# A change to a kernel

A Trainium2 kernel in raw Bass. Each change is traced through the code before it is run; then its result is given, and at the end why.

## The inputs

From the reference program:

~~~python
D_MODEL = 1024
BATCH = 1
SEQ = 256
DEPTH = 2
CTX_LEN = 256
GRID_W = 64
CHUNK = GRID_W
D_MIX = D_MODEL
M_W = D_MIX // 2
M_H = 4
M_DH = M_W // M_H
F_W = D_MIX // 4
F_G = 4
C_W = D_MIX // 4
C_G = 4
CONV_K = 31
FFN_HIDDEN = 2816
N_EXPERTS = 8
TOP_K = 2
EPS = 1e-6
N_DENSE = (DEPTH + 1) // 2
N_MOE = DEPTH // 2
O_Q = 0
O_K = O_Q + M_W
O_V = O_K + M_W
O_O = O_V + M_W
O_G = O_O + M_W
O_F = O_G + 4 * M_H
O_CU = O_F + F_W
O_CG = O_CU + C_W
P_IN = O_CG + C_W
kernel_name = "hybrid_mlstm_fourier_conformer_moe_dit"
_drawn_inputs = setup_inputs
def setup_inputs(seed: int = 0) -> dict:
    key = jax.random.key(seed)
    ks = jax.random.split(key, 26)
    D = D_MODEL
    def nrm(k, shape, s):
        return jax.random.normal(k, shape, jnp.float32) * s
    f_bias = jnp.linspace(3.0, 6.0, M_H, dtype=jnp.float32)
    b_gate = jnp.concatenate([
        nrm(ks[9], (DEPTH, M_H), 0.1),
        f_bias + nrm(ks[10], (DEPTH, M_H), 0.1),
        nrm(ks[11], (DEPTH, M_H), 0.1),
        f_bias + nrm(ks[12], (DEPTH, M_H), 0.1)], axis=-1)
    return {
        "x": nrm(ks[0], (BATCH, SEQ, D), 1.0),
        "c": nrm(ks[1], (BATCH, D), 1.0),
        "ctx": nrm(ks[2], (BATCH, CTX_LEN, D), 1.0),
        "c_ctx": nrm(ks[3], (D,), 1.0),
        "norm1_g": 1.0 + nrm(ks[4], (DEPTH, D), 0.02),
        "norm2_g": 1.0 + nrm(ks[5], (DEPTH, D), 0.02),
        "w_mod": nrm(ks[6], (DEPTH, D, 6 * D), 0.5 * D ** -0.5),
        "b_mod": nrm(ks[7], (DEPTH, 6 * D), 0.02),
        "w_in": nrm(ks[8], (DEPTH, D, P_IN), D ** -0.5),
        "b_gate": b_gate,
        "mlstm_norm_g": 1.0 + nrm(ks[13], (DEPTH, M_W), 0.02),
        "conv_dw": nrm(ks[14], (DEPTH, CONV_K, C_W), CONV_K ** -0.5),
        "conv_db": nrm(ks[15], (DEPTH, C_W), 0.02),
        "conv_norm_g": 1.0 + nrm(ks[16], (DEPTH, C_W), 0.02),
        "conv_norm_b": nrm(ks[17], (DEPTH, C_W), 0.02),
        "w_out": nrm(ks[18], (DEPTH, D_MIX, D), D_MIX ** -0.5),
        "ffn_w_gate_up": nrm(ks[19], (N_DENSE, D, 2 * FFN_HIDDEN), D ** -0.5),
        "ffn_w_down": nrm(ks[20], (N_DENSE, FFN_HIDDEN, D), FFN_HIDDEN ** -0.5),
        "moe_w_router": nrm(ks[21], (N_MOE, D, N_EXPERTS), D ** -0.5),
        "moe_b_router": nrm(ks[22], (N_MOE, N_EXPERTS), 0.01),
        "moe_w_gate_up": nrm(ks[23], (N_MOE, N_EXPERTS, D, 2 * FFN_HIDDEN), D ** -0.5),
        "moe_w_down": nrm(ks[24], (N_MOE, N_EXPERTS, FFN_HIDDEN, D), FFN_HIDDEN ** -0.5),
        "final_norm_g": 1.0 + nrm(ks[25], (D,), 0.02),
    }
def setup_inputs(seed=0):
    import zlib
    import numpy as np
    out = dict(_drawn_inputs(seed))
    spreads = {}
    factors = {'norm1_g': 3.955,
     'norm2_g': 2.901,
     'mlstm_norm_g': 5.777,
     'conv_db': 5.735,
     'conv_norm_g': 5.35,
     'conv_norm_b': 8.0,
     'moe_b_router': 5.67,
     'final_norm_g': 2.805}
    for name, (base, spread) in spreads.items():
        noise = np.random.default_rng([zlib.crc32(name.encode()), seed]).standard_normal(out[name].shape)
        drawn = base * np.exp(spread * noise) if base else spread * noise
        out[name] = __import__('jax').numpy.asarray(drawn.astype(out[name].dtype))
    for name, factor in factors.items():
        out[name] = (out[name] * factor).astype(out[name].dtype)
    return out
~~~

## The kernel

This version passes the check below. Parts that the changes do not touch are left out, as marked.

~~~python
import concourse.bass as bass
from concourse import mybir
from contextlib import ExitStack
P = 128
D = 1024
KT = D // P
CTX = 256
LAT = 256
TOK = CTX + LAT
NTB = TOK // P
LTB = LAT // P
LAYERS = 2
MW = 512
MH = 4
# ... lines 15 to 20 left out
NE = 8
# ... lines 22 to 26 left out
SPL = 3
# ... lines 28 to 36 left out
C_ID, C_ONE, C_GRP, C_UT, C_IOTA, C_MF, C_MB = [P * i for i in range(7)]
# ... lines 38 to 40 left out
C_EPS = C_BD + 256
# ... lines 42 to 73 left out
def build(nc, x, c, ctx, c_ctx, norm1_g, norm2_g, w_mod, b_mod, w_in, b_gate, mlstm_norm_g, conv_dw, conv_db,
# ... lines 75 to 80 left out
    AX = mybir.AxisListType
    es = ExitStack()
    with es:
# ... lines 84 to 93 left out
        def put(name, shape, dt=f32):
            start = -(-base[0] // 32) * 32
            n = 4
            for d in shape[1:]:
                n *= d
            base[0] = start + n
            return at_byte(name, start, shape, dt)
        xT = put("xT", [P, KT, TOK])
        raw = put("raw", [P, RAW, UNITW])
        wH = put("wH", [P, SPL, UNITW], f32r)
        wL = put("wL", [P, SPL, UNITW], f32r)
        const = put("const", [P, NCONST])
        vec = put("vec", [P, NVEC])
        cond = put("cond", [P, KT, 2])
        mod = put("mod", [P, LAYERS, 48, 2])
        amp = put("amp", [P, LAYERS, 2, KT, 2])
        wr = put("wr", [P, KT, NE])
        rbias = put("rbias", [P, NE])
        gbias = put("gbias", [16, LAYERS])
        acol = put("acol", [P, 2, NTB, 8])
        floorc = put("floorc", [P, 2 * NTB, MH])
        dmax = put("dmax", [P, 8])
# ... lines 116 to 121 stand in the diff
        h_at, l_at = base[0] - 8 * KT * TOK, base[0] - 4 * KT * TOK
        ident = const[:, C_ID:C_ID + P]
        ones = const[:, C_ONE:C_ONE + P]
        grp = const[:, C_GRP:C_GRP + P]
        before = const[:, C_UT:C_UT + P]
        iota = const[:, C_IOTA:C_IOTA + P]
# ... lines 128 to 131 left out
        eps = const[:, C_EPS:C_EPS + 1]
# ... lines 133 to 166 left out
        hlat = u("hlat", 0, [P, KT, LAT], region=l_at)
        hxtok = u("hxtok", 0, [P, LTB, D])
# ... lines 169 to 171 left out
        ysb = u("ysb", 5120, [P, D])
        pick = u("pick", 6144, [P, LTB, P])
        wpick = u("wpick", 6400, [P, LTB, P])
        spread = u("spread", 6656, [P, LAT])
        NITEM = 2 * NE
        slotpos = u("slotpos", 6912, [P, LTB, 24])
        gatecol = u("gatecol", 6960, [P, LTB, 24])
        rt = u("rt", 7008, [P, 160])
        actT = [u(f"actT{x}", 7168 + 2816 * i, [P, NHT, P], f32r) for i, x in enumerate("HL")]
        outsb = u("outsb", 0, [P, LTB, D], region=h_at)
# ... lines 182 to 185 left out
        bank = [es.enter_context(nc.psum_tensor(f"bank{i}", [P, NCOL], f32)) for i in range(8)]
# ... lines 187 to 193 left out
        dve_step = sem("dve_step")
# ... lines 195 to 212 left out
        hh_ready = [[sem(f"hh_ready_{a}{b}") for b in range(2)] for a in range(LAYERS)]
# ... lines 214 to 264 left out
        pos_mm = sem("pos_mm")
        route_ready = sem("route_ready")
        pick_ready = sem("pick_ready")
# ... lines 268 to 278 left out
        spread_ready = sem("spread_ready")
        down_mm = sem("down_mm")
        y_ready = sem("y_ready")
# ... lines 282 to 315 left out
        for layer in range(LAYERS):
# ... lines 317 to 324 left out
        place = {(name, layer, i): n for n, (name, layer, i, _) in enumerate(stream)}
# ... lines 326 to 350 left out
        def mod_place(g, half):
            return place["mod", g // MODC, 2 * (g % MODC) + half]
        mod_bank = bank[4]
        CHUNK0 = GROUPS[1][0]
        def head_unit(layer, t, which):
            return GROUPS[layer + 1][1] - 2 * MH + t, which
# ... lines 357 to 377 left out
        def streams_of(layer, both=False):
# ... lines 379 to 381 left out
        def _(sp):
# ... lines 383 to 397 left out
            with nc.allow_non_contiguous_dma(reason="a few small vectors"):
                sp.dma_start(gbias[:, :], b_gate.rearrange("l r -> r l")).then_inc(small_in, 16)
                sp.dma_start(wr[:, :, :], moe_w_router[0].rearrange("(k p) e -> p k e", p=P)).then_inc(small_in, 16)
                sp.dma_start(rbias[:, :], moe_b_router.to_broadcast([P, NE])).then_inc(small_in, 16)
# ... lines 402 to 415 left out
            sp.wait_ge(route_ready, 1)
# ... lines 417 to 423 left out
            sp.wait_ge(out_stored, 16 * LTB)
        @block.tensor
        def _(pe):
            mm = nc.tensor.matmul
# ... lines 428 to 439 left out
            def mod_half_chunk(g, half):
                group = next(i for i, (a, b) in enumerate(GROUPS) if a <= g < b)
                first, end = GROUPS[group]
                if g == first and half == 0 and group:
                    pe.wait_ge(mod_col, group)
                w = halves(pe, "mod", g // MODC, 2 * (g % MODC) + half)
                at = ROWS - 4 - 4 * (g - first)
                for j in range(4):
                    k = 4 * half + j
                    for m in range(2):
                        last = mm(mod_bank[0:ROWS, :], condz[:, k, at:at + ROWS], w[m][:, j, :],
                                  start=g == first and k == 0 and m == 0, stop=g == end - 1 and k == KT - 1 and m == 1)
                last.then_inc(mod_mm if half else mod_half, 1)
            def mod_chunk(layer, g):
                if layer == 0:
                    mod_half_chunk(g, 0)
                    mod_half_chunk(g, 1)
            def norm_sum(layer, i, lo, hi):
                for k in range(KT):
                    pe.wait_ge(sq_ready[layer][i], k + 1)
                    last = mm(sum_bank(layer, i)[:, lo:hi], ones, sq[:, k, lo:hi], start=k == 0, stop=k == KT - 1)
                last.then_inc(ssq_done, 1)
            def projections(layer):
# ... lines 463 to 480 left out
                for n in range(3, len(outputs_of[layer])):
# ... lines 482 to 487 left out
                    if kind in ("gi", "gf"):
                        pe.wait_ge(proj_ready[layer], output_count(layer, "g", 0))
                        last = mm(proj_bank(n)[0:8, :], perm[0 if kind == "gi" else 1], gates16[:, :], start=True, stop=True)
# ... lines 491 to 506 left out
            def fourier_channels(layer):
                fb = [2, 3, 5, 6]
                pe.wait_ge(croot_ready[layer], 2)
                for s in streams_of(layer):
                    for ct in range(2):
                        b = bank[fb[s * 2 + ct]]
                        for j in range(2):
                            tb = 2 * s + j
                            last = mm(b[:, j * 256:(j + 1) * 256], fT[:, ct, tb * P:(tb + 1) * P], dftc, start=True, stop=True)
                        last.then_inc(fab_mm[layer], 1)
            def fourier_positions(layer):
                pe.wait_ge(fab_ready[layer], 2 * len(streams_of(layer)))
                for ct in range(2):
                    for s in streams_of(layer):
                        for j in range(2):
                            tb = 2 * s + j
                            o = bank[2 + ct][:, s * 256:(s + 1) * 256]
                            mm(o, fab[:, tb, ct, 0:P], cosn[:, j, :], start=j == 0, stop=False)
                            last = mm(o, fab[:, tb, ct, P:2 * P], sinn[:, j, :], start=False, stop=j == 1)
                    last.then_inc(fy_mm[layer], 1)
            def heads(layer):
                lo, hi = cols(layer, False)
                tbs = range(NTB) if layer == 0 else range(LTB, NTB)
                def scores(h):
                    for s in range(NTB):
                        a, z = (lo, hi) if s < 2 else (CTX, TOK)
                        o = bank[s][:, a:z] if s < 2 else bank[2][:, (s - 2) * LAT:(s - 1) * LAT]
                        last = mm(o, kT[:, h, s * P:(s + 1) * P], qT[:, h, a:z], start=True, stop=True)
                    last.then_inc(score_mm[layer], 1)
                def running_max(t):
                    h, d = divmod(t, 2)
                    mm(bank[3][:, lo:hi], ident[0:8, d * MH + h:d * MH + h + 1].to_broadcast([8, P]),
                       rowsg[4 + d][:, lo:hi], start=True, stop=True).then_inc(mbc_mm[layer], 1)
                def read_values(t):
                    h, d = divmod(t, 2)
                    for tb in tbs:
# ... lines 543 to 546 left out
                        for n, s in enumerate(keys):
                            last = mm(o, prob[:, d, s, tb * P:(tb + 1) * P], vtok[:, s, h, :],
# ... lines 549 to 552 left out
                pe.wait_ge(proj_ready[layer], len(outputs_of[layer]))
                scores(0)
                running_max(0)
# ... lines 556 to 569 stand in the diff
                mod_transposes(layer + 1)
            def conv_mean(layer):
                lo, hi = cols(layer, False)
                pe.wait_ge(conv_ready, layer + 1)
                for ct in range(2):
                    last = mm(bank[5 + ct][:, lo:hi], grp, acc2[:, ct, lo:hi], start=True, stop=True)
                    last.then_inc(cmean_mm[layer], 1)
            def conv_variance(layer):
                lo, hi = cols(layer, False)
                for ct in range(2):
                    pe.wait_ge(csq_ready[layer], ct + 1)
                    last = mm(bank[5 + ct][:, lo:hi], grp, csq[:, ct, lo:hi], start=True, stop=True)
                    last.then_inc(cvar_mm[layer], 1)
            def out_projection(layer):
                lo, hi = cols(layer, False)
                tbs = range(NTB) if layer == 0 else range(LTB, NTB)
                def share(m, k, start, stop):
                    w = halves(pe, "wout", layer, m // 2)
# ... lines 588 to 664 left out
            for g in range(*GROUPS[0]):
                mod_half_chunk(g, 0)
                mod_half_chunk(g, 1)
            mod_transposes(0)
            for layer in range(LAYERS):
# ... lines 670 to 675 left out
                mod_chunk(layer, CHUNK0 + 1)
                heads(layer)
                out_projection(layer)
# ... lines 679 to 690 stand in the diff
                    for j in range(4):
                        k = 4 * half + j
                        last = tp(bank[2 + 2 * b + half][:, j * P:(j + 1) * P], hlat[:, k, b * P:(b + 1) * P], ident)
                    last.then_inc(hxtok_tp, 1)
            pe.wait_ge(mask_ready, 1)
            mask = rt[:, 0:16].rearrange("p (b e) -> p b e", b=LTB)
            mm(bank[1][:, 0:8], before, mask[:, 0, :], start=True, stop=True)
            mm(bank[1][:, 8:16], ones, mask[:, 0, :], start=True, stop=False)
            mm(bank[1][:, 8:16], before, mask[:, 1, :], start=False, stop=True)
            mm(bank[1][:, 16:24], ones, mask[:, 0, :], start=True, stop=False)
            mm(bank[1][:, 16:24], ones, mask[:, 1, :], start=False, stop=True).then_inc(pos_mm, 1)
            def gather():
                for k in range(KT):
                    for b in range(LTB):
                        last = mm(bank[6 + k // 4][:, (k % 4) * P:(k % 4 + 1) * P], hxtok[:, b, k * P:(k + 1) * P],
                                  pick[:, b, :], start=b == 0, stop=b == LTB - 1)
                last.then_inc(gather_mm, 1)
            def scatter(r):
                for j in range(4):
                    m = 4 * r + j
                    last = mm(bank[6 + j // 2][:, (j % 2) * LAT:(j % 2 + 1) * LAT], ysb[:, m * P:(m + 1) * P], spread[:, :],
# ... lines 712 to 720 left out
            def expert_halves(item, p):
                pe.wait_ge(unit_ready, item * EXP + (BASE + p + 1))
                return [view(t, (BASE + p) % SPL, "mlp", p) for t in (wH, wL)]
            pe.wait_ge(hxtok_ready, 4)
            pe.wait_ge(pick_ready, 1)
            gather()
            pe.sem_inc(down_mm, 1)
            n_items = pe.value_load(nitems[0:1, 0:1], min_val=NE, max_val=2 * NE)
            with pe.Fori(0, n_items) as item:
                pe.wait_ge(hte_ready, item + 1)
                for j in range(GU):
                    pe.wait_ge(act_ready, item * GU + j + (2 if j == 0 else 1))
                    for half in range(2):
# ... lines 734 to 739 left out
                    if j < 2:
                        if j == 0:
                            pe.wait_ge(y_ready, item + 1)
                            pe.wait_ge(spread_ready, item + 1)
                        pe.wait_ge(xacc_ready, 2 * item + j + 1)
                        scatter(j)
                    if j == 4:
                        pe.wait_ge(spread_ready, item + 2)
                    if j >= 1:
                        transposes(item, j - 1)
                    if j == 3:
                        pe.wait_ge(wpick_ready, item + 1)
                        pe.wait_ge(actT_ready, item * GU + 4)
                        for b in range(LTB):
                            last = tp(bank[3][:, 256 + b * P:256 + (b + 1) * P], wpick[:, b, :], ident)
                        last.then_inc(spread_tp, 1)
                pe.wait_ge(pick_ready, item + 2)
# ... lines 757 to 768 left out
            pe.wait_ge(y_ready, n_items + 1)
            pe.wait_ge(spread_ready, n_items + 1)
# ... lines 771 to 775 left out
            for k in range(KT):
                pe.wait_ge(fsq_ready, k + 1)
                last = mm(bank[0][:, 0:LAT], ones, sqf[:, k, :], start=k == 0, stop=k == KT - 1)
            last.then_inc(fssq_mm, 1)
            for b in range(LTB):
# ... lines 781 to 788 left out
        def _(sc):
            act_fn = nc.scalar.activation
            split = [0]
            def high_to(n):
                while split[0] < min(n, BASE + 2):
                    m = split[0]
                    name = stream[m][0] if m < BASE else "mlp"
                    sc.wait_ge(raw_in[m % RAW], 32 * (m // RAW + 1))
                    if m >= SPL:
                        sc.wait_ge(*consumed(m - SPL))
                    act_fn(unit_cols(wH, m % SPL, name), unit_cols(raw, m % RAW, name), ACT.Copy).then_inc(high_ready, 1)
                    split[0] += 1
# ... lines 801 to 808 stand in the diff
                    if layer == 0 and i == 0:
                        sc.wait_ge(xt_ready, k + 1)
                    elif i == 1:
# ... lines 812 to 815 left out
            def norm(layer, i):
                lo, hi = cols(layer, i == 0)
                sc.wait_ge(ssq_done, 2 * layer + i + 1)
                act_fn(rstd[:, lo:hi], sum_bank(layer, i)[:, lo:hi], ACT.Sqrt, bias=eps, scale=1.0 / D).then_inc(root_ready, 1)
# ... lines 820 to 822 left out
                for k in range(KT):
                    sc.wait_ge(xr_ready[layer][i], k + 1)
                    for s in streams_of(layer, i == 0):
                        if layer == 1 and i == 1:
                            o = hlat[:, k, :]
# ... lines 828 to 831 left out
                    last.then_inc(hh_ready[layer][i], 1)
            def mixer(layer):
                lo, hi = cols(layer, False)
                first_o = output_count(layer, *next(v for v in outputs_of[layer] if v[0] == "o")) - 1
                for n, (kind, i) in enumerate(outputs_of[layer]):
                    b = proj_bank(n)
                    if unit_of(kind, i):
                        name, part = unit_of(kind, i)
                        high_to(place[name, layer, part] + SPL)
# ... lines 841 to 856 left out
                    elif kind == "k":
                        o = act_fn(kT[:, i, :], b[:, :], ACT.Copy, scale=float(P) ** -0.5)
# ... lines 859 to 869 left out
                    if n == first_o + 2:
                        for ct in range(2):
                            sc.wait_ge(cvar_mm[layer], ct + 1)
                            act_fn(csq[:, ct, lo:hi], bank[5 + ct][:, lo:hi], ACT.Sqrt, bias=eps).then_inc(croot_ready[layer], 1)
                    if kind == "gf":
                        sc.wait_ge(nabs_ready[layer], 1)
                        act_fn(rowsg[2][:, :], rowsg[2][:, :], ACT.Exp).then_inc(nabs_ready[layer], 1)
                        sc.wait_ge(nabs_ready[layer], 2)
                        act_fn(rowsg[2][:, :], rowsg[2][:, :], ACT.Ln, bias=1.0).then_inc(ln_ready, 1)
                    if (kind, i) == ("k", MH - 1):
# ... lines 880 to 882 left out
                        for d in range(2):
                            m = bank[7][:, 64 + 32 * d:96 + 32 * d].rearrange("p (b r) -> p b r", b=NTB)
                            last = act_fn(floorc[:, d * NTB:(d + 1) * NTB, :], m[:, :, d * MH:(d + 1) * MH], ACT.Exp)
# ... lines 886 to 901 left out
                    sc.wait_ge(csil_ready[layer], ct + 1)
                    act_fn(y2[0][:, 2 + ct, lo:hi], acc2[:, ct, lo:hi], ACT.Copy).then_inc(csil_ready[layer], 1)
                for ct in range(2):
# ... lines 905 to 910 stand in the diff
                    h, d = divmod(t, 2)
                    sc.wait_ge(mbc_mm[layer], t + 1)
                    if h:
                        sc.wait_ge(out_mm[layer], t - 1)
                    sc.wait_ge(dm_ready[layer], t + 1)
                    for s in range(NTB):
                        diag, full, _ = causal_cols(d, s, layer == 1)
                        bias = acol[:, d, s, d * MH + h:d * MH + h + 1]
                        for a, z in full:
                            last = act_fn(prob[:, d, s, a:z], bank[3][:, a:z], ACT.Exp, bias=bias, scale=-1.0)
                        if diag is not None:
                            last = act_fn(prob[:, d, s, diag * P:(diag + 1) * P], dm[:, diag, :], ACT.Exp, bias=bias)
                    last.then_inc(e_ready[layer], 1)
                b0 = 0 if layer == 0 else LTB
                decay(0)
# ... lines 926 to 934 stand in the diff
                        sc.wait_ge(hs_ready[layer], h + 1)
                        if h:
                            sc.wait_ge(ss_ready, MH * layer + h)
                        act_fn(hsq[:, b0:NTB, :], Hs[:, b0:NTB, h * P:(h + 1) * P], ACT.Square).then_inc(hsq_ready, 1)
# ... lines 939 to 944 stand in the diff
                    sc.wait_ge(yt_tp[layer], h + 1)
                    w = V_MG + layer * MH + h
                    act_fn(y1[0][:, h, lo:hi], bank[h][:, lo:hi], ACT.Copy, scale=vec[:, w:w + 1]).then_inc(yh_ready[layer], 1)
# ... lines 948 to 955 left out
            for layer in range(LAYERS):
                norm_squares(layer, 0)
                if layer == 0:
                    high_to(SPL)
# ... lines 960 to 963 left out
                if layer == 0:
                    for j in range(GU):
                        high_to(place["mlp", 0, 2 * j + 1] + SPL)
# ... lines 967 to 979 left out
                    for n in range(DN):
                        if n < DN - 1:
# ... lines 982 to 987 stand in the diff
                act_fn(hxtok[:, b, half * NCOL:(half + 1) * NCOL], bank[2 + n][:, :], ACT.Copy).then_inc(hxtok_ready, 1)
            sc.wait_ge(wdiff_ready, 1)
            act_fn(rt[:, 88:90], rt[:, 88:90], ACT.Exp).then_inc(wexp_ready, 1)
# ... lines 991 to 998 left out
            def high(item, p, ahead=False):
# ... lines 1000 to 1005 left out
                else:
# ... lines 1007 to 1009 left out
                    elif p - SPL < 2 * GU:
                        sc.wait_ge(gu_mm, item * (2 * GU) + p - SPL + 1)
                    else:
                        sc.wait_ge(down_mm, item * DN + (p - SPL - 2 * GU + 2))
                act_fn(wH[:, n % SPL, :], raw[:, n % RAW, :], ACT.Copy).then_inc(high_ready, 1)
# ... lines 1015 to 1017 left out
            sc.wait_ge(route_ready, 1)
            n_items = sc.value_load(nitems[0:1, 0:1], min_val=NE, max_val=2 * NE)
            with sc.Fori(0, n_items) as item:
                for j in range(GU):
# ... lines 1022 to 1026 left out
                    if j == 1:
                        sc.wait_ge(y_ready, item + 1)
# ... lines 1029 to 1038 left out
                act_fn(ysb[:, 0:NCOL], bank[4][:, :], ACT.Copy)
                act_fn(ysb[:, NCOL:D], bank[5][:, :], ACT.Copy).then_inc(y_ready, 1)
# ... lines 1041 to 1044 left out
            act_fn(rsf[:, :], bank[0][:, 0:LAT], ACT.Sqrt, bias=eps, scale=1.0 / D).then_inc(froot_ready, 1)
# ... lines 1046 to 1050 left out
        def _(dve):
            V = nc.vector
            steps = [0]
            def link(ins):
                steps[0] += 1
                ins.then_inc(dve_step, 1)
                dve.wait_ge(dve_step, steps[0])
# ... lines 1058 to 1062 left out
            def low_to(n):
                while split[0] < min(n, BASE + 2):
                    m = split[0]
                    name = stream[m][0] if m < BASE else "mlp"
                    dve.wait_ge(high_ready, m + 1)
                    V.tensor_tensor(unit_cols(wL, m % SPL, name), unit_cols(raw, m % RAW, name),
                                    f(unit_cols(wH, m % SPL, name)), ALU.subtract).then_inc(unit_ready, 1)
                    split[0] += 1
# ... lines 1071 to 1076 left out
            def mod_cols(group):
# ... lines 1078 to 1083 left out
                for s in range(2):
                    last = V.tensor_tensor(o[:, :, :, s], rows_of[:, :, :, s], bias, ALU.add)
                last.then_inc(mod_col, 1)
            def mod_low(layer, g):
                if layer == 0:
                    low_to(mod_place(g, 1) + SPL)
            def amplitude(layer, i):
# ... lines 1091 to 1094 left out
                V.tensor_tensor(amp[:, layer, i], amp[:, layer, i], g, ALU.mult).then_inc(amp_ready[layer][i], 1)
            def norm(layer, i):
# ... lines 1097 to 1108 left out
                def low(k):
                    dve.wait_ge(hh_ready[layer][i], k + 1)
# ... lines 1111 to 1115 left out
                for k in range(KT):
                    if latent_only:
                        if k >= 2:
                            dve.wait_ge(hh_ready[layer][i], k - 1)
# ... lines 1120 to 1130 left out
            def gates(layer):
                R = [r[:, :] for r in rowsg]
                dve.wait_ge(proj_ready[layer], output_count(layer, "gf", 0))
                ins = V.scalar_tensor_tensor(R[2], R[1], -1.0, R[1], ALU.mult, ALU.min)
# ... lines 1135 to 1158 left out
                for d in range(2):
                    ins = V.scalar_tensor_tensor(R[2 + d], R[2 + d], -1.0, R[4 + d], ALU.mult, ALU.subtract)
                    if d == 0:
                        link(ins)
                    else:
                        ins.then_inc(gate_rows, 1)
            def convolution(layer):
                ss = slice(0, 2) if layer == 0 else slice(1, 2)
                lo, hi = cols(layer, False)
                n0 = place["g", layer, 0]
                dve.wait_ge(proj_ready[layer], output_count(layer, "cg", 1))
                for ct in range(2):
                    v = apad[:, ct, ss, HALF:HALF + CTX]
                    link(V.tensor_tensor(v, v, sigc[:, ct, lo:hi].rearrange("p (s t) -> p s t", t=CTX), ALU.mult))
                ahead = 6
                for t in range(TAPS):
                    if t % 7 == 6:
                        ahead += 1
                        low_to(n0 + ahead)
                    for ct in range(2):
                        at = V_DW + layer * 2 * TAPS + t * 2 + ct
                        src = apad[:, ct, ss, t:t + CTX]
                        if t == 0:
                            db = vec[:, V_DB + 2 * layer + ct:V_DB + 2 * layer + ct + 1]
                            mark(V.tensor_scalar(acc[:, ct, ss, :], src, vec[:, at:at + 1], db, ALU.mult, ALU.add))
                        else:
                            dve.wait_ge(dve_step, steps[0] - 1)
                            mark(V.scalar_tensor_tensor(acc[:, ct, ss, :], src, vec[:, at:at + 1], acc[:, ct, ss, :],
                                                        ALU.mult, ALU.add))
                dve.wait_ge(dve_step, steps[0])
                dve.sem_inc(conv_ready, 1)
                low_to(place["o", layer, 0] + SPL)
            def conv_norm(layer):
# ... lines 1192 to 1196 left out
                for ct in range(2):
                    dve.wait_ge(croot_ready[layer], ct + 1)
                    link(V.reciprocal(csq[:, ct, lo:hi], csq[:, ct, lo:hi]))
                    V.tensor_tensor(acc2[:, ct, lo:hi], acc2[:, ct, lo:hi], csq[:, ct, lo:hi],
                                    ALU.mult).then_inc(cnorm_ready[layer], 1)
                low_to(place["o", layer, 1] + SPL)
# ... lines 1203 to 1214 left out
            def heads(layer):
                tbs = list(range(NTB)) if layer == 0 else list(range(LTB, NTB))
                b0 = tbs[0]
                def differences(h, d):
                    dve.wait_ge(mbc_mm[layer], 2 * h + d + 1)
                    V.tensor_tensor(dm[:, b0:NTB, :], masks[d].unsqueeze(1).to_broadcast([P, NTB - b0, P]),
                                    bank[3][:, b0 * P:TOK].rearrange("p (b t) -> p b t", t=P),
                                    ALU.subtract).then_inc(dm_ready[layer], 1)
                def weigh(h, d):
# ... lines 1224 to 1226 left out
                    for s in range(NTB):
                        for a, z in causal_cols(d, s, layer == 1)[2]:
                            sco = bank[s][:, a:z] if s < 2 else bank[2][:, (s - 2) * LAT + a - CTX:(s - 2) * LAT + z - CTX]
                            last = V.tensor_tensor(prob[:, d, s, a:z], prob[:, d, s, a:z], sco, ALU.mult)
                    last.then_inc(p_ready[layer], 1)
                def normalise(h):
                    dve.wait_ge(out_mm[layer], 2 * h + 2)
                    groups = [[i for i in (range(3 * g, min(3 * g + 3, 8))) if i % NTB in tbs] for g in range(3)]
                    for step in range(2):
                        for g, ids in enumerate(groups):
# ... lines 1237 to 1239 left out
                            if step == 0:
                                mark(V.scalar_tensor_tensor(o, den, -1.0, floorc[:, i0:i0 + n, h], ALU.mult, ALU.max))
# ... lines 1242 to 1245 left out
                    for d in range(2):
                        link(V.reciprocal(rden[:, d * NTB + b0:(d + 1) * NTB], dmax[:, d * NTB + b0:(d + 1) * NTB]))
                    num = lambda idx: bank[5 + idx // 3][:, (idx % 3) * 129:(idx % 3) * 129 + P]
                    for tb in tbs:
                        mark(V.tensor_scalar(Hs[:, tb, h * P:(h + 1) * P], num(tb), rden[:, tb:tb + 1], None, ALU.mult))
                    last = None
                    for tb in tbs:
                        idx = NTB + tb
                        dve.wait_ge(dve_step, steps[0] - (len(tbs) - 1 - (tb - b0)))
                        last = V.scalar_tensor_tensor(Hs[:, tb, h * P:(h + 1) * P], num(idx), rden[:, idx:idx + 1],
                                                      Hs[:, tb, h * P:(h + 1) * P], ALU.mult, ALU.add)
                    last.then_inc(hs_ready[layer], 1)
                def sum_squares(h):
                    dve.wait_ge(hsq_ready, MH * layer + h + 1)
                    V.tensor_reduce(ss16.rearrange("p (b h) -> p b h", h=MH)[:, b0:NTB, h],
                                    (hsq_last if h == MH - 1 else hsq)[:, b0:NTB, :], AX.X, ALU.add).then_inc(ss_ready, 1)
                dve.wait_ge(ycat_ready[layer], 4)
                differences(0, 0)
                mod_low(layer, CHUNK0 + 2)
# ... lines 1265 to 1279 stand in the diff
                sum_squares(MH - 1)
                mod_cols(layer + 1)
                amplitude(layer, 1)
                if layer == 0:
                    amplitude(1, 0)
            def after_heads(layer):
                lo, hi = cols(layer, False)
                tbs = list(range(NTB)) if layer == 0 else list(range(LTB, NTB))
                b0 = tbs[0]
                dve.wait_ge(hroot_ready, layer + 1)
                link(V.reciprocal(ss16[:, 4 * b0:16], ss16[:, 4 * b0:16]))
                for h in range(MH):
                    for tb in tbs:
                        v = Hs[:, tb, h * P:(h + 1) * P]
                        last = V.scalar_tensor_tensor(v, v, ss16[:, 4 * tb + h:4 * tb + h + 1], sigo[:, tb, h * P:(h + 1) * P],
                                                      ALU.mult, ALU.mult)
                    last.then_inc(ytok_ready, 1)
                for h in range(MH):
                    dve.wait_ge(yh_ready[layer], h + 1)
                    w = V_MG + layer * MH + h
                    V.scalar_tensor_tensor(y1[1][:, h, lo:hi], bank[h][:, lo:hi], vec[:, w:w + 1], f(y1[0][:, h, lo:hi]),
                                           ALU.mult, ALU.subtract).then_inc(ycat_ready[layer], 1)
            def residual(layer):
                for m in range(KT):
                    low_to(place["wout", layer, m // 2] + SPL)
                    dve.wait_ge(wout_mm[layer], m + 1)
                    last = None
                    for s in streams_of(layer):
                        v = xT[:, m, s * 256:(s + 1) * 256]
                        last = V.scalar_tensor_tensor(v, wout_bank(m)[:, s * 256:(s + 1) * 256], mod[:, layer, 16 + m, s:s + 1],
                                                      v, ALU.mult, ALU.add)
# ... lines 1311 to 1319 left out
            low_to(SPL)
            for layer in range(LAYERS):
# ... lines 1322 to 1325 left out
                link(V.memset(vtok[:, :, :, P:P + 1], 1.0))
                n0 = place["g", layer, 0]
                low_to(n0 + SPL + 1)
                gates(layer)
                low_to(n0 + SPL + 3)
# ... lines 1331 to 1337 left out
                if layer == 0:
                    for j in range(GU):
                        low_to(place["mlp", 0, 2 * j + 1] + SPL)
                        for t in range(2):
# ... lines 1342 to 1344 left out
                            V.tensor_tensor(act0[:, i, :], sil0[:, t, :], bank[4 * (j % 2) + 2 * t + 1][:, :],
                                            ALU.mult).then_inc(act0_ready, 1)
# ... lines 1347 to 1352 left out
                    for n in range(DN):
# ... lines 1354 to 1356 left out
                        low_to(place["mlp", 0, 2 * GU + n] + SPL)
                    for m in range(KT):
                        dve.wait_ge(down0_mm, NHT - 4 + m + 1)
                        last = None
                        for s in range(2):
                            v = xT[:, m, s * 256:(s + 1) * 256]
                            last = V.scalar_tensor_tensor(v, bank[m][:, s * 256:(s + 1) * 256], mod[:, 0, 40 + m, s:s + 1],
# ... lines 1364 to 1369 stand in the diff
            hot = rt[:, 32:64].rearrange("p (r b e) -> p r b e", r=2, b=LTB)
            tie = rt[:, 64:80].rearrange("p (b e) -> p b e", b=LTB)
            top = rt[:, 80:84].rearrange("p (r b) -> p r b", r=2)
            tmx = rt[:, 84:86]
            wts = rt[:, 86:90].rearrange("p (r b) -> p r b", r=2)
            down_to = iota[:, 0:NE]
            desc = rt[:, 96:104]
            gat = rt[:, 104:120].rearrange("p (b e) -> p b e", b=LTB)
            cnt = rt[:, 120:128]
# ... lines 1379 to 1386 stand in the diff
                link(V.tensor_tensor(tie, tie, desc.unsqueeze(1).to_broadcast([P, LTB, NE]), ALU.mult))
                link(V.tensor_reduce(tmx, tie, AX.X, ALU.max))
                link(V.tensor_tensor(hot[:, r], desc.unsqueeze(1).to_broadcast([P, LTB, NE]),
                                     tmx.unsqueeze(2).to_broadcast([P, LTB, NE]), ALU.is_equal))
                if r == 0:
# ... lines 1392 to 1420 stand in the diff
                    m = 4 * r + j
                    v = xT[:, m, CTX:TOK]
                    last = V.scalar_tensor_tensor(v, bank[6 + j // 2][:, (j % 2) * LAT:(j % 2 + 1) * LAT],
                                                  mod[:, 1, 40 + m, 1:2], v, ALU.mult, ALU.add)
                last.then_inc(xacc_ready, 1)
            def low(item, p, ahead=False):
                n = BASE + p
                dve.wait_ge(high_ready, item * EXP + (BASE + p + 1 + (EXP if ahead else 0)))
                V.tensor_tensor(wL[:, n % SPL, :], raw[:, n % RAW, :], f(wH[:, n % SPL, :]), ALU.subtract).then_inc(unit_ready, 1)
# ... lines 1430 to 1435 left out
                last.then_inc(hte_ready, 1)
            def transposed_low(item, j):
                dve.wait_ge(actTh_ready, item * GU + j + 1)
# ... lines 1439 to 1447 stand in the diff
            gathered_low(0)
            n_items = dve.value_load(nitems[0:1, 0:1], min_val=NE, max_val=2 * NE)
            with dve.Fori(0, n_items) as item:
                dve.wait_ge(gather_mm, item + 1)
                build_pick(item + 1)
                for b in range(LTB):
                    last = V.tensor_scalar(wpick[:, b, :], iota, slotpos[:, b, bass.ds(item, 1)],
                                           gatecol[:, b, bass.ds(item, 1)], ALU.is_equal, ALU.mult)
                last.then_inc(wpick_ready, 1)
                for j in range(GU):
# ... lines 1458 to 1461 left out
                    V.tensor_tensor(act[:, j % 2, :], sil[:, j % 2, :], bank[j % 2][:, 256:512], ALU.mult).then_inc(act_ready, 1)
# ... lines 1463 to 1468 left out
                    if j == 3:
                        dve.wait_ge(spread_tp, item + 1)
                        V.tensor_copy(spread[:, :], bank[3][:, 256:512]).then_inc(spread_ready, 1)
# ... lines 1472 to 1483 left out
            link(V.reciprocal(rsf[:, :], rsf[:, :]))
            for k in range(KT):
                v = xT[:, k, CTX:TOK]
                V.scalar_tensor_tensor(v, v, vec[:, V_FIN + k:V_FIN + k + 1], rsf[:, :], ALU.mult, ALU.mult).then_inc(fin_ready, 1)
# ... lines 1488 to 1534 left out
~~~

## The check

Each version is built for the chip and then run in the instruction-level simulator with its race detector on. The run must end, and the outputs must be finite and agree with the reference within bounds. A version can fail by a data race, a semaphore race, a deadlock, NaN or inf, wrong values, a read of memory that it has not written, or a refusal by the build. The simulator fills memory that was never written with NaN and refuses most reads of bytes that still belong to an earlier tile. The race detector takes semaphore waits and drains, with what follows from them, as order. Queue order serves between TensorE's matmuls and transposes, except in the row-tile case below; on another engine it does not order a compute instruction's write after an earlier compute instruction's read, whatever the distance. It also counts as data races, when nothing orders them, two engines on one PSUM bank and 32-partition quadrant, reads included; two matmuls from different row tiles of one tiling mode into one bank and quadrant; and two Pool instructions in which different Q7 cores both read or both write the same 16 partitions, the cores being counted from each operand's start partition. A wait on an engine's compute instruction covers its earlier compute instructions. Most reads of SBUF or PSUM bytes last written under another tensor's name are refused, padding included.

## Change 1, to the kernel above

~~~diff
--- before.py
+++ after.py
@@ -116,6 +116,7 @@
         rden = put("rden", [P, 8])
         ss16 = put("ss16", [P, 16])
         nitems = put("nitems", [1, 2], i32)
+        scrap = put("scrap", [1, 1])
         hH = put("hH", [P, KT, TOK], f32r)
         hL = put("hL", [P, KT, TOK], f32r)
         area = -(-base[0] // 32) * 32
@@ -556,14 +557,14 @@
                 mod_chunk(layer, CHUNK0 + 2)
                 mod_chunk(layer, CHUNK0 + 3)
                 for t in range(2 * MH):
-                    mod_half_chunk(*head_unit(layer, t, 0))
                     if t < 2 * MH - 1:
                         pe.wait_ge(e_ready[layer], t + 1)
                         running_max(t + 1)
-                    mod_half_chunk(*head_unit(layer, t, 1))
+                    mod_half_chunk(*head_unit(layer, t, 0))
                     pe.wait_ge(p_ready[layer], t + 1)
                     if t % 2 and t < 2 * MH - 1:
                         scores(t // 2 + 1)
+                    mod_half_chunk(*head_unit(layer, t, 1))
                     if t % 2 == 0 and t:
                         pe.wait_ge(hs_ready[layer], t // 2)
                     read_values(t)
@@ -679,12 +680,11 @@
                 norm_sum(layer, 1, *cols(layer, False))
                 if layer == 0:
                     dense_mixer()
-            pe.wait_ge(hh_ready[1][1], KT)
             pe.wait_ge(small_in, 16 * 3)
-            for b in range(LTB):
-                for k in range(KT):
-                    last = mm(bank[0][:, b * NE:(b + 1) * NE], hlat[:, k, b * P:(b + 1) * P], wr[:, k, :],
-                              start=k == 0, stop=k == KT - 1)
+            for k in range(KT):
+                pe.wait_ge(hh_ready[1][1], k + 1)
+                for b in range(LTB):
+                    last = mm(bank[b][:, 0:NE], hlat[:, k, b * P:(b + 1) * P], wr[:, k, :], start=k == 0, stop=k == KT - 1)
             last.then_inc(logit_mm, 1)
             for b in range(LTB):
                 for half in range(2):
@@ -801,8 +801,11 @@
             def mod_high(layer, g):
                 if layer == 0:
                     high_to(mod_place(g, 1) + SPL)
+            def warm(func):
+                act_fn(scrap[:, :], eps[0:1, :], func)
             def norm_squares(layer, i):
                 lo, hi = cols(layer, i == 0)
+                warm(ACT.Sqrt)
                 for k in range(KT):
                     if i == 1 and k % 2 == 0:
                         high_to(place["wout", layer, k // 2] + SPL)
@@ -905,6 +908,7 @@
                     sc.wait_ge(fy_mm[layer], ct + 1)
                     act_fn(y2[0][:, ct, lo:hi], bank[2 + ct][:, lo:hi], ACT.Copy).then_inc(fyh_ready[layer], 1)
                 mod_high(layer, CHUNK0 + 1)
+                warm(ACT.Exp)
                 sc.wait_ge(gate_cols[layer], 2)
                 sc.wait_ge(fy_mm[layer], 2)
                 def decay(t):
@@ -926,9 +930,9 @@
                 mod_high(layer, CHUNK0 + 2)
                 mod_high(layer, CHUNK0 + 3)
                 for t in range(2 * MH):
-                    high_to(mod_place(*head_unit(layer, t, 0)) + SPL)
                     if t < 2 * MH - 1:
                         decay(t + 1)
+                    high_to(mod_place(*head_unit(layer, t, 0)) + SPL)
                     high_to(mod_place(*head_unit(layer, t, 1)) + SPL)
                     if t % 2 == 0 and t:
                         h = t // 2 - 1
@@ -939,6 +943,7 @@
                 sc.wait_ge(hs_ready[layer], MH)
                 sc.wait_ge(out_mm[layer], 2 * MH)
                 act_fn(hsq_last[:, b0:NTB, :], Hs[:, b0:NTB, (MH - 1) * P:MH * P], ACT.Square).then_inc(hsq_ready, 1)
+                warm(ACT.Sqrt)
                 sc.wait_ge(ss_ready, MH * (layer + 1))
                 act_fn(ss16[:, :], ss16[:, :], ACT.Sqrt, bias=eps, scale=1.0 / P).then_inc(hroot_ready, 1)
                 for h in range(MH):
@@ -982,6 +987,7 @@
                             hidden_high(2 * n + 2)
                             hidden_high(2 * n + 3)
                         high_to(place["mlp", 0, 2 * GU + n] + SPL)
+            warm(ACT.Exp)
             for n in range(4):
                 sc.wait_ge(hxtok_tp, n + 1)
                 b, half = n // 2, n % 2
@@ -1265,15 +1271,17 @@
                 weigh(0, 0)
                 mod_low(layer, CHUNK0 + 3)
                 for t in range(2 * MH):
-                    low_to(mod_place(*head_unit(layer, t, 0)) + SPL)
                     if t < 2 * MH - 1:
                         differences(*divmod(t + 1, 2))
+                    low_to(mod_place(*head_unit(layer, t, 0)) + SPL - 1)
+                    if t < 2 * MH - 1:
                         if t % 2 == 0 and t:
                             normalise(t // 2 - 1)
                         if t % 2 and t > 1:
                             sum_squares((t - 3) // 2)
                         weigh(*divmod(t + 1, 2))
-                    low_to(mod_place(*head_unit(layer, t, 1)) + SPL)
+                    low_to(mod_place(*head_unit(layer, t, 1)) + SPL - 1)
+                low_to(place["wout", layer, 1] + 1)
                 sum_squares(MH - 2)
                 mod_rows(layer + 1)
                 normalise(MH - 1)
@@ -1364,6 +1372,8 @@
                                                           v, ALU.mult, ALU.add)
                         last.then_inc(x2_ready, 1)
             dve.sem_inc(act_ready, 2)
+            V.memset(ysb[:, :], 0.0).then_inc(y_ready, 1)
+            V.memset(spread[:, :], 0.0).then_inc(spread_ready, 1)
             dve.wait_ge(logit_mm, 1)
             mask = rt[:, 0:16].rearrange("p (b e) -> p b e", b=LTB)
             lg = rt[:, 16:32].rearrange("p (b e) -> p b e", b=LTB)
@@ -1379,8 +1389,8 @@
             posn = rt[:, 128:144].rearrange("p (b e) -> p b e", b=LTB)
             mxc = rt[:, 144:145]
             link(V.tensor_scalar(desc, down_to, -1.0, float(NE), ALU.mult, ALU.add))
-            link(V.tensor_tensor(lg, bank[0][:, 0:16].rearrange("p (b e) -> p b e", b=LTB),
-                                 rbias[:, :].unsqueeze(1).to_broadcast([P, LTB, NE]), ALU.add))
+            for b in range(LTB):
+                link(V.tensor_tensor(lg[:, b, :], bank[b][:, 0:NE], rbias[:, :], ALU.add))
             for r in range(2):
                 link(V.tensor_reduce(top[:, r, :], lg, AX.X, ALU.max))
                 link(V.tensor_tensor(tie, lg, top[:, r, :].unsqueeze(2).to_broadcast([P, LTB, NE]), ALU.is_equal))
@@ -1392,29 +1402,30 @@
                     link(V.scalar_tensor_tensor(lg, hot[:, 0], -3e38, lg, ALU.mult, ALU.add))
             V.tensor_tensor(mask, hot[:, 0], hot[:, 1], ALU.add).then_inc(mask_ready, 1)
             V.tensor_tensor(wts[:, 1, :], top[:, 1, :], top[:, 0, :], ALU.subtract).then_inc(wdiff_ready, 1)
+            link(V.memset(gatecol[:, :, :], 0.0))
+            link(V.memset(slotpos[:, :, :], -1.0))
+            dve.wait_ge(pos_mm, 1)
+            link(V.scalar_tensor_tensor(posn, bank[1][:, 0:16].rearrange("p (b e) -> p b e", b=LTB), 1.0, mask, ALU.add, ALU.mult))
+            for r in range(2):
+                link(V.tensor_scalar(slotpos[:, :, r * NE:(r + 1) * NE], posn, -1.0 - P * r, None, ALU.add))
+            def build_pick(item):
+                last = None
+                for b in range(LTB):
+                    last = V.tensor_scalar(pick[:, b, :], iota, slotpos[:, b, bass.ds(item, 1)], None, ALU.is_equal)
+                last.then_inc(pick_ready, 1)
+            build_pick(0)
+            link(V.tensor_reduce(mxc, bank[1][:, 16:24], AX.X, ALU.max))
+            link(V.tensor_scalar(mxc, mxc, float(P), float(NE), ALU.is_gt, ALU.mult))
+            link(V.tensor_scalar(nitems[0:1, 0:1], mxc[0:1, :], float(NE), None, ALU.add))
+            dve.sem_inc(route_ready, 1)
             dve.wait_ge(wexp_ready, 1)
             link(V.tensor_scalar(wts[:, 0, :], wts[:, 1, :], 1.0, None, ALU.add))
             link(V.reciprocal(wts[:, 0, :], wts[:, 0, :]))
             link(V.tensor_tensor(wts[:, 1, :], wts[:, 1, :], wts[:, 0, :], ALU.mult))
             link(V.tensor_tensor(gat, hot[:, 0], wts[:, 0, :].unsqueeze(2).to_broadcast([P, LTB, NE]), ALU.mult))
             link(V.tensor_tensor(tie, hot[:, 1], wts[:, 1, :].unsqueeze(2).to_broadcast([P, LTB, NE]), ALU.mult))
-            link(V.memset(gatecol[:, :, :], 0.0))
-            link(V.memset(slotpos[:, :, :], -1.0))
             for r in range(2):
                 link(V.tensor_tensor(gatecol[:, :, r * NE:(r + 1) * NE], gat, tie, ALU.add))
-            dve.wait_ge(pos_mm, 1)
-            link(V.scalar_tensor_tensor(posn, bank[1][:, 0:16].rearrange("p (b e) -> p b e", b=LTB), 1.0, mask, ALU.add, ALU.mult))
-            for r in range(2):
-                link(V.tensor_scalar(slotpos[:, :, r * NE:(r + 1) * NE], posn, -1.0 - P * r, None, ALU.add))
-            link(V.tensor_reduce(mxc, bank[1][:, 16:24], AX.X, ALU.max))
-            link(V.tensor_scalar(mxc, mxc, float(P), float(NE), ALU.is_gt, ALU.mult))
-            link(V.tensor_scalar(nitems[0:1, 0:1], mxc[0:1, :], float(NE), None, ALU.add))
-            dve.sem_inc(route_ready, 1)
-            def build_pick(item):
-                last = None
-                for b in range(LTB):
-                    last = V.tensor_scalar(pick[:, b, :], iota, slotpos[:, b, bass.ds(item, 1)], None, ALU.is_equal)
-                last.then_inc(pick_ready, 1)
             def accumulate(r):
                 last = None
                 for j in range(4):
@@ -1439,9 +1450,6 @@
                 ks = slice(2 * j, 2 * j + 2)
                 V.tensor_tensor(actT[1][:, ks, :], bank[2 + j % 2][:, 0:256].rearrange("p (i t) -> p i t", i=2),
                                 f(actT[0][:, ks, :]), ALU.subtract).then_inc(actT_ready, 1)
-            build_pick(0)
-            V.memset(ysb[:, :], 0.0).then_inc(y_ready, 1)
-            V.memset(spread[:, :], 0.0).then_inc(spread_ready, 1)
             dve.sem_inc(xacc_ready, 1)
             dve.sem_inc(act_tp, 2)
             dve.sem_inc(actT_ready, 2)
~~~

### Trace

1. The hunks, in order.
- Allocation: `scrap` [1,1] is added after `nitems`. hH, hL and the area start from a base rounded to 32 bytes.
- PE `heads`: the order becomes running_max, half 0, p_ready, scores, half 1.
- PE router: bank[0] columns 0:16 become bank[0] and bank[1] columns 0:8, with hh_ready taken per k.
- ACT: `warm` writes scrap and is called in norm_squares, before decay, before the head root and before the hxtok copies. high_to moves after decay.
- DVE `heads`: low_to bounds drop by one, and a low_to for wout 1 is added.
- DVE: the ysb and spread memsets move above the logit_mm wait, and the logit add is split over two banks.
- DVE routing: slotpos, `build_pick(0)`, nitems and route_ready move above the wexp_ready wait, with `build_pick(0)` before nitems.

2. Scrap. It adds 4 bytes, rounded to 32. The operand is one partition of SBUF in and out on ScalarE, which is legal. Could two warms race on scrap? After the Sqrt warm in norm_squares, the squares raise sq_ready, PE raises ssq_done, and ACT waits `sc.wait_ge(ssq_done, 2 * layer + i + 1)`. That covers the earlier warm. After the Exp warm, `last.then_inc(e_ready[layer], 1)` leads through PE and DVE to `sc.wait_ge(hs_ready[layer], MH)`. After the head Sqrt warm, hroot_ready leads to ytok_ready, yt_tp and the wait on yt_tp. Each pair is ordered.

3. Is eps written before the first warm? In layer 0 the warm precedes `sc.wait_ge(xt_ready, k + 1)`. The const load and ACT's opening lines are left out, so nothing is decided here.

4. PE heads, first trip, t=0. `pe.wait_ge(e_ready[layer], 1)` is met by decay(0), and running_max(1) gives mbc 2. Let u be the half-0 unit of t. DVE runs differences(1), then low_to(u+2), which covers u and u+1. ACT had raised the high parts that far before this trip, as the following middle trip shows. PE takes u, waits p_ready 1 (weigh(0,0), before the loop), then takes u+1.

5. Middle trip, t=3. decay(4) waits mbc_mm 5, out_mm 3 and dm_ready 5. PE issued read_values(2) before running_max(4), so out_mm reaches 3. The previous trip's high_to(u'+1+3), with u'=u-2, covers units up to u+1, so DVE's low_to(u+2) is served. ACT's unit u+2 reuses the slot of u-1, the half-1 unit of t=2, which PE consumed before running_max(4). scores(2) follows p_ready 4, after weigh(1,1) has read the old scores.

6. Last trip, t=7. running_max and decay are skipped. PE needs u and u+1, and DVE's two low_to calls cover u through u+2. The added `low_to(place["wout", layer, 1] + 1)` asks for wout 1 only. If the stream has wout 0 and 1 next, that is u+3, whose slot held u; PE consumes u after e_ready and running_max, with no dependence on a later DVE step. No cycle shows in the printed lines.

7. Router. With k outermost, b=0 goes to bank[0] and b=1 to bank[1]. Would interleaved groups clear one another? On trn2 a first matmul clears the written bits over its whole 2 KiB bank, as the Trainium skill's PSUM page states, and two banks keep the groups apart. The later `mm(bank[1][:, 0:8], before, mask[:, 0, :], ...)` follows mask_ready, which DVE raises after its linked reads of both banks. hlat[:, k] is covered by hh_ready k+1.

8. Memsets of ysb (5120 to 6143) and spread (6656 to 6911). They now run before logit_mm. Could norm buffers of layer 1 still be read there? The offsets of the norm buffers are left out, so the question stays open.

9. Routing inputs. posn needs bank[1] and mask: pos_mm is raised after PE waited mask_ready, so the wait covers the mask write. slotpos is memset and both halves are written with link, so build_pick(0) reads finished bytes. gatecol is used only by DVE, after linked writes, so raising route_ready before gatecol is harmless to the readers of nitems.

10. Who reads nitems, and behind which wait? ACT has `sc.wait_ge(route_ready, 1)` directly before its value_load. SP also waits route_ready. DVE linked its own write. PE has, with no line left out between:
`pe.wait_ge(hxtok_ready, 4)`, `pe.wait_ge(pick_ready, 1)`, `gather()`, `pe.sem_inc(down_mm, 1)`, `n_items = pe.value_load(nitems[0:1, 0:1], ...)`.
There is no route_ready wait.

11. Before the change, `build_pick(0)` came after the linked write of nitems and after route_ready, so pick_ready = 1 implied that nitems was written. After it, DVE's order is slotpos, `build_pick(0)` raising pick_ready to 1, reduce into mxc, is_gt, then `V.tensor_scalar(nitems[0:1, 0:1], ...)`. So pick_ready = 1 comes three DVE instructions before the nitems write.

12. Does another PE wait cover the write? hxtok_ready 4 comes from ACT copies that wait only on hxtok_tp, ahead of ACT's wdiff_ready wait. mask_ready is earlier still on DVE. The early y_ready and spread_ready increments are not waited on here and also precede the write. PE's next waits, such as hte_ready, stand inside the loop, after value_load. Nothing orders the read.

13. Can gather's length save it? It issues 16 matmuls, but the sequencer waits only for dispatch, not completion, as the PSUM page of the Trainium skill says for sequencer work; and elapsed time is not an order to the detector. The read may even come first and take unwritten bytes, a second face of the same fault.

14. The finding is an unordered PE read and DVE write of the four bytes of nitems, present on every schedule. A report as unwritten memory is possible if the load comes first. The eps read and the early memsets remain open on unseen lines, and a fault there would mostly be a race too. The forecast is a data race.

Verdict before the run: it fails with a data race (chance of passing: 4 in 100).

### Result

The version failed with a data race.

~~~text
RaceCondition: Single-core race (core 0)
READ(nitems_66) without proper synchronization with prior op WRITE(nitems_66) which is DVE instruction #778, but this READ is only synchronized with DVE instructions through #775.
Prior Instruction I-9052 : DVE TensorScalarPtr wait:S[dve_step]>=273 out=[dt.int32@nitems_66_set:[[2, 1], [1, 1]]] in=[dt.float32@rt_119_set+144:[[160, 1], [1, 1]], 8] op0=AluOpType.add reverse0=False op1=AluOpType.bypass reverse1=False apply_transpose=False is_tensor_scalar_addr=False is_scalar_tensor_tensor=False is_tensor_tensor_scan=False negate_second_output=False  update:S[dve_step]++1
Current Instruction I-5573 :  PE TensorLoad out=[R[PE_tmp_load_nitems_66_5572]] in=[dt.int32@nitems_66_set:[[2, 1], [1, 1]]] 
~~~

## Trying a fix

Steps 10 to 12 found it: DVE #778 writes `nitems`, while PE's load is ordered only through #775, `build_pick(0)`'s last instruction. #776 and #777 make `mxc`. PE needs its own `route_ready` wait at the load, which keeps the early gather; SP, ACT and DVE are already ordered.

~~~diff
--- before.py
+++ after.py
@@ -726,4 +726,5 @@
             gather()
             pe.sem_inc(down_mm, 1)
+            pe.wait_ge(route_ready, 1)
             n_items = pe.value_load(nitems[0:1, 0:1], min_val=NE, max_val=2 * NE)
             with pe.Fori(0, n_items) as item:
~~~

DVE raises `route_ready` after its linked write of `nitems`, so the wait orders the load. No cycle appears: between `pick_ready` and `route_ready` DVE needs nothing further from PE, and `pos_mm` is issued earlier. PE's rewrite of bank[1] follows `hte_ready`, which covers DVE's reduce. The wait takes no space. The remaining risk is a hidden fault in the loop's left-out lines; the run already passed the warms and early memsets without a report. Chance of passing: 93 in 100.

The patched version passed the check.

The run bears out that PE's load of `nitems` was not ordered after DVE's write; a chip did not run it. The patch cures the fault: `route_ready` follows the linked write. It keeps the early `gather()` and gives up only an earlier load of the trip count. Moving `build_pick(0)` back below the `nitems` write would also mend it, but would take back that part of the change. No hunk was tested alone.

## Why change 1 failed

A wait on an engine's compute instruction covers that instruction and, as the check's text says, its earlier compute instructions; by itself it covers no later one. Before the change, `build_pick(0)` stood after the linked `nitems` write, so `pick_ready` protected PE's load as well as the gather.

A chip is exposed too (not run). The Trainium skill's architecture overview has engines synchronise only through semaphores. PE could load an old value and run a different trip count from ACT and DVE, giving wrong results or a hang.

The trace in hindsight. The forecast was right, and by the real cause; steps 10 to 12 decided it.

Step 6 is false where it says, for t=7, "PE consumes u after e_ready and running_max". The guard `if t < 2 * MH - 1:` skips both on that trip, so PE goes straight to half 0.

Step 4 points to step 5 for ACT's high parts, but step 5 argues from a previous trip, which t=0 does not have; the calls before the loop must cover them, and the stream order that this rests on is left out. Step 3 (`eps`), step 8 (early memsets) and the stream order in step 6 rested on left-out lines too. The patched version keeps those lines and passes, which settles them for the simulator only. The unwritten read that step 14 allowed for is not what was reported.

To carry over. When a producer's semaphore increment is moved earlier, list every consumer of that semaphore and check what else each reads or writes that the old position had covered.
